# A change to a kernel

A Trainium2 kernel in raw Bass. Each change is traced through the code before it is run; then its result is given, and at the end why.

## The inputs

From the reference program:

~~~python
D_MODEL = 1024
BATCH = 1
SEQ = 256
DEPTH = 1
GRID_W = 64
CTX_LEN = 256
N_MOD = 6
EPS = 1e-6
MLA_HEADS = 4
MLA_Q_RANK = 256
MLA_KV_RANK = 128
MLA_NOPE = 128
MLA_ROPE = 64
MLA_V = 128
MLA_QK = MLA_NOPE + MLA_ROPE
ROPE_AXIS = MLA_ROPE // 2
ROPE_BASE = 10000.0
Q_BLOCK = 128
ML_HEADS = 4
ML_QK = 64
ML_V = 128
ML_CHUNK = 64
CONV_W = 3
FGATE_BIAS_LO = 3.0
FGATE_BIAS_HI = 6.0
MLA_COLS = MLA_Q_RANK + MLA_KV_RANK + MLA_ROPE
ML_COLS = 2 * ML_HEADS * ML_QK + 2 * ML_HEADS * ML_V + 4 * ML_HEADS
IN_COLS = MLA_COLS + ML_COLS
MIX_WIDTH = MLA_HEADS * MLA_V + ML_HEADS * ML_V
PEER_HEADS = 8
N_KEYS = 128
N_EXPERTS = N_KEYS * N_KEYS
PEER_DK = 256
PEER_DKH = PEER_DK // 2
PEER_TOPK = 16
PEER_BLOCK = 128
DEPTH_2 = 2
HEAD_DIM = 64
N_ATTN_HEADS = 8
ATTN_WIDTH = N_ATTN_HEADS * HEAD_DIM
DILATED_PATTERNS = ((128, 1), (512, 4), (2048, 16))
ROPE_THETA = 10000.0
NEG_INF = -1e30
N_DELTA_HEADS = 4
DELTA_DK = 128
DELTA_DV = 128
DELTA_K_WIDTH = N_DELTA_HEADS * DELTA_DK
def setup_inputs(seed=0):
    out = dict(first_inputs(seed))
    for name, value in second_inputs(seed + 1).items():
        if name != "x":
            out[name + "_2"] = value
    return out
def setup_inputs(seed=0):
    import zlib
    import numpy as np
    out = dict(_drawn_inputs(seed))
    spreads = {}
    factors = {'g_norm1': 8.0,
     'g_cq': 8.0,
     'g_ckv': 8.0,
     'g_qn': 8.0,
     'g_kn': 8.0,
     'b_igate': 64.0,
     'g_mlstm': 51.064,
     'g_norm2': 22.992,
     'ffn_conv_b_2': 26.751,
     'dn_norm_w_2': 8.0,
     'norm_pre_mix_2': 4.618,
     'norm_post_mix_2': 7.254,
     'norm_pre_ffn_2': 5.313,
     'norm_post_ffn_2': 7.549}
    for name, (base, spread) in spreads.items():
        noise = np.random.default_rng([zlib.crc32(name.encode()), seed]).standard_normal(out[name].shape)
        drawn = base * np.exp(spread * noise) if base else spread * noise
        out[name] = __import__('jax').numpy.asarray(drawn.astype(out[name].dtype))
    for name, factor in factors.items():
        out[name] = (out[name] * factor).astype(out[name].dtype)
    return out
~~~

## The kernel

This version passes the check below. Parts that the changes do not touch are left out, as marked.

~~~python
from contextlib import ExitStack
import numpy as np
import concourse.bass as bass
from concourse import mybir
F32 = mybir.dt.float32
U32 = mybir.dt.uint32
ALU = mybir.AluOpType
ACT = mybir.ActivationFunctionType
AX = mybir.AxisListType
P = 128
D = 1024
KT = D // P
SEQ, CTX = 256, 256
ALL = SEQ + CTX
EPS = 1e-6
# ... lines 16 to 24 left out
DH = 4
# ... lines 26 to 33 left out
IDENT = 0
TRI = IDENT + P
ONES = TRI + 4 * P
# ... lines 37 to 43 left out
BASE = NCONST
def constants():
# ... lines 46 to 60 left out
    t = np.arange(SEQ)
    diff = t[:, None] - t[None, :]
    count = np.zeros((SEQ, SEQ))
# ... lines 64 to 82 left out
def mlstm_masks():
    t = np.arange(SEQ)
# ... lines 85 to 90 left out
def program(nc, a, out):
    with ExitStack() as ctx:
        sems = {}
        def sem(name):
            if name not in sems:
                sems[name] = ctx.enter_context(nc.semaphore(name))
            return sems[name]
# ... lines 98 to 103 left out
        AR = ctx.enter_context(nc.sbuf_tensor("arena", [P, AR_N], F32))
        PS = ctx.enter_context(nc.psum_tensor("psum", [P, 8, 512], F32))
        def v(at, *dims, of=AR, parts=P):
            n = int(np.prod(dims))
            assert at + n <= of.shape[-1], (at, dims)
            ap = of[0:parts, at:at + n]
            names = "abcd"[:len(dims)]
            if len(dims) == 1:
                return ap
            return ap.rearrange(f"p ({' '.join(names)}) -> p {' '.join(names)}", **dict(zip(names[1:], dims[1:])))
# ... lines 114 to 119 left out
        ident = v(IDENT, P)
        tri = v(TRI, 4, P)
        ones = v(ONES, 2, P)
# ... lines 123 to 149 left out
        QF = v(R8, 2, SEQ)
# ... lines 151 to 161 left out
        MIXT = v(R4, KT, SEQ)
# ... lines 163 to 202 left out
        XTP = v(0, KT, SEQ, of=XT)
# ... lines 204 to 207 left out
        MIX2 = v(BASE + 2048, KT, SEQ)
        V2 = v(BASE + 4096, 2, 512)
        Z2 = v(BASE + 5120, 2, 512)
        CV = v(BASE + 6144, 12, SEQ)
        DQF = v(BASE + 6144, 4, SEQ)
        DKF = v(BASE + 7168, 4, SEQ)
        UU = v(BASE + 8192, 2, 512)
        TQ = v(BASE + 9216, 3, 2, 512)
        C0 = BASE + 12288
        QKR = v(C0, 2, 2, 512)
        RTMP = v(C0 + 2048, 2, 512)
        TI = v(C0, 8, P)
        TU = v(C0 + 1024, 8, P)
# ... lines 221 to 227 stand in the diff
        BROWS = v(C0 + 8192, 2, 4, P)
        AT = v(C0 + 9728, 3, 4, P)
        ETMP = v(C0 + 8192, 2, 2, 3, P)
        EPT = v(C0 + 9728, 2, 2, 3, P)
        QKDT = v(2048, 4, 3, P, of=XT)
        OSLOTS, HELD = 5, 4
        MO = v(C0, 2, D)
        YSQ = v(C0 + 3072, D)
        YG = v(C0, 4, 2, SEQ)
        GU = [v(C0 + 3072, 2, SEQ), v(C0 + 3584, 2, SEQ), v(C0 + 7424, 2, SEQ), v(3072, 2, SEQ, of=XT)]
        GU += [v(C0 + 11264 + 512 * n, 2, SEQ) for n in range(3)] + [v(C0 + 4096 + 512 * n, 2, SEQ) for n in range(4)]
        MON = v(C0 + 6144, 2, D)
        BAC = v(C0 + 12800, SEQ)
        TB = [v(at_, 3, 4, 2 * P) for at_ in (BASE + 2048, C0 + 8192)]
        ASUM = [v(BASE + 5120, 4, P), v(BASE + 5632, 4, P), v(2048, 4, P, of=XT), v(2560, 4, P, of=XT)]
        CB = v(C0 + 2048, 2, 2, SEQ)
        CP1, CP5, CP35, CU2, CU3 = (v(C0 + 6144 + 256 * n, 2, P) for n in range(5))
        ASUM2 = [v(BASE + 3072, 4, P), v(BASE + 3584, 4, P), v(2048, 4, P, of=XT), v(2560, 4, P, of=XT)]
        CVT = [v(at_, 3, 4, 2 * P) for at_ in (BASE + 9216, C0, BASE + 9216)]
        CVB = [v(at_, 2, 2, SEQ) for at_ in (C0 + 6656, C0 + 5120, C0 + 6656)]
        VP1, VP5, VP35, VU2, VU3 = (v(C0 + 11264 + 256 * n, 2, P) for n in range(5))
        V2T = v(C0 + 8192, 3, 4, 2 * P)
        OT12 = [v(C0 + 8192 + 1024 * n, 2, 512) for n in range(2)]
        OT4 = [v(at_, 512) for at_ in (C0 + 10240, BASE + 2048, BASE + 2560, BASE + 3072)]
        OS = [v(BASE + 3584 + 512 * n, 3, P) for n in range(2)]
        COUT = v(BASE + 8192, 2, D)
        CQ1, CQ5, OU2 = v(C0 + 2048, 512), v(C0 + 2560, 512), v(2560, 512, of=XT)
# ... lines 255 to 261 left out
        SS, MS, RS, HALF, MX, SM, RC, MN = (small(32) for _ in range(8))
# ... lines 263 to 276 left out
        DOT = v(2592, 2, PICKS, of=XT)
# ... lines 278 to 301 left out
        def ada_loads(lo, hi):
            for b in range(lo, hi):
                loads.append(lambda n, b=b: [(slot8(n, 512), cols(a["w_ada"][0], b * 512, b * 512 + 512))])
# ... lines 305 to 307 left out
        for b in range(4):
            loads.append(lambda n: [])
        loads.append(lambda n: [])
        def in_loads(lo):
            loads.append(lambda n: [(slot8(n, 512), cols(a["w_in"][0], lo, lo + 512))])
        in_loads(448)
        ada_loads(4, 7)
        loads.append(lambda n: [
# ... lines 316 to 323 left out
        for half in range(2):
            loads.append(lambda n, half=half: [(
                RING[:, n % WSLOTS, 0:4 * D].rearrange("p (k n) -> p k n", k=4),
                a["w_out"][0].rearrange("(k p) n -> p k n", p=P)[:, 4 * half:4 * half + 4, :])])
        for b in range(4):
            loads.append(lambda n, b=b: [(slot8(n, 512), cols(a["w_pq"][0], b * 512, b * 512 + 512))])
# ... lines 330 to 332 left out
        for L in range(DEPTH):
            for lo, hi in WIN2:
                if (L, lo) == (0, 512):
                    loads.append(lambda n: [])
                    continue
                loads.append(lambda n, L=L, lo=lo, hi=hi: [(slot8(n, hi - lo), cols(a["w_in_2"][L], lo, hi))])
            for b in range(2):
                loads.append(lambda n, L=L, b=b: [(slot8(n, 512), cols(a["w_out_2"][L], b * 512, b * 512 + 512))])
            for b in range(FBLK):
                loads.append(lambda n, L=L, b=b: [
# ... lines 343 to 345 left out
        for L in range(DEPTH):
# ... lines 347 to 352 left out
        for n, fn in enumerate(loads):
            count[SLOTS[n]] += 16 * len(fn(SLOTS[n]))
            landed.append(count[SLOTS[n]])
# ... lines 356 to 360 left out
        d_full, d_free, a_full, a_free = sem("d_full"), sem("d_free"), sem("a_full"), sem("a_free")
        block = ctx.enter_context(nc.Block())
        @block.tensor
        def _(pe):
            mm, turn = nc.tensor.matmul, nc.tensor.transpose
            c = {"d": 0, "a": 0, "w": 0}
            def bank_d():
                c["d"] += 1
                if c["d"] > 4:
                    pe.wait_ge(d_free, c["d"] - 4)
                return PS[:, (c["d"] - 1) % 4, :]
            def bank_a():
                c["a"] += 1
                if c["a"] > 4:
                    pe.wait_ge(a_free, c["a"] - 4)
                return PS[:, 4 + (c["a"] - 1) % 4, :]
# ... lines 377 to 383 left out
            LE, NGT, GE, NLT = (tri[:, n, :] for n in range(4))
            ONE, NONE = ones[:, 0, :], ones[:, 1, :]
# ... lines 386 to 415 left out
            def tokens_turned(n):
                pe.wait_ge(sem("hn_ready"), n + 1)
                for h in range(2):
                    o = bank_a()
                    for q in range(4):
                        ins = turn(o[:, q * P:(q + 1) * P], HN[:, n, (4 * h + q) * P:(4 * h + q + 1) * P], ident)
# ... lines 422 to 565 left out
            sums = [[[(1, NONE), (0, NGT)], [(1, NGT)], [(2, LE)], [(2, ONE), (3, LE)]],
# ... lines 567 to 700 left out
            def h2_back(i, bank, ready):
                for h in range(2):
                    o = bank()
                    for q in range(4):
                        ins = turn(o[:, q * P:(q + 1) * P], H2T[i][:, 4 * h + q, :], ident)
# ... lines 706 to 709 left out
            o = bank_a()
# ... lines 711 to 716 left out
            coming = {6: lambda: scores(0, 1), 27: lambda: scores(0, 2), 34: lambda: h2_turned(1), 50: lambda: scores(0, 3),
                      PICKS - 12: lambda: h2_back(1, bank_a, a_full)}
# ... lines 719 to 724 left out
            def transposed(m, i, count):
                pe.wait_ge(sem("hn2_ready"), count)
                for h in range(2):
                    o = bank_a()
                    for q in range(4):
                        ins = turn(o[:, q * P:(q + 1) * P], HN2[:, i, (4 * h + q) * P:(4 * h + q + 1) * P], ident)
# ... lines 731 to 765 left out
            for L in range(DEPTH):
                m = following if L else first
                at["L"].append(m)
# ... lines 769 to 807 left out
                def attend():
# ... lines 809 to 817 left out
                    if 1 <= h <= PAIRS:
                        pe.wait_ge(sem("at_p"), PAIRS * L + h)
                        for e in range(2):
                            o = bank_a()
                            for s in range(3):
                                ins = turn(o[:, s * P:(s + 1) * P], ETMP[:, (h - 1) % 2, e, s, :], ident)
                            ins.then_inc(a_full, 1)
                        turned.append(c["a"])
                    if h >= 2:
                        h -= 2
                        pe.wait_ge(a_free, turned[h])
                        o = bank_a()
# ... lines 830 to 835 left out
                at["mix_w"].append(c["w"])
# ... lines 837 to 847 left out
                for wh in range(2):
                    pe.wait_ge(sem("rot2"), 2 * L + wh + 1)
                    for g in range(2):
                        o = bank_a()
                        for q in range(4):
                            f, i = 2 * g + q // 2, q % 2
                            ins = turn(o[:, q * P:(q + 1) * P], QKR[:, wh, i, f * P:(f + 1) * P], ident)
# ... lines 855 to 865 left out
                o = bank_a()
                for k in range(KT):
                    g = 32 * (k % 4)
                    ins = mm(o[g:g + 32, 0:SEQ], zw[:, k, 488:520], XTP[:, k, :], start=k < 4, stop=k >= 4)
                ins.then_inc(a_full, 1)
                m["ba_groups"] = c["a"]
                def rates():
                    pe.wait_ge(sem("four_ready"), 1)
                    pe.wait_ge(a_free, m["ba_groups"])
                    o = bank_a()
# ... lines 876 to 885 left out
                def decays_spread():
                    pe.wait_ge(d_free, m["gc"])
                    for g in range(2):
                        o = bank_d()
                        for q in range(4):
# ... lines 891 to 896 stand in the diff
                    t1, t2, t4 = (CVT[b][:, n, :, :] for n in range(3))
                    o = bank_d()
                    products(o, 0, 0, 0, w, XTP[:, 0:4, 0:P])
                    products(o, 1, 4, 0, w, XTP[:, 4:8, 0:P]).then_inc(d_full, 1)
                    m["conv"].append(c["d"])
                    o = bank_d()
                    pe.wait_ge(sem("x_sums"), L + 1)
                    products(o, 0, 4, 256, w, ASUM2[3])
                    pe.wait_ge(sem("cv_sums"), 16 * L + 4 * b + 5)
                    products(o, 1, 0, 0, t1, ASUM2[0]).then_inc(d_full, 1)
                    if b == 0:
# ... lines 908 to 913 stand in the diff
                    products(o, 0, 0, 0, t2, ASUM2[1])
                    products(o, 1, 0, 256, w, ASUM2[2]).then_inc(d_full, 1)
                    m["conv"].append(c["d"])
                    o = bank_d()
                    pe.wait_ge(sem("cv_sums"), 16 * L + 4 * b + 8)
                    products(o, 0, 0, 0, t4, XTP[:, 4:8, P:2 * P]).then_inc(d_full, 1)
                    was_read("d")
                    if b < 2:
# ... lines 922 to 951 stand in the diff
                wout = [weights(512), weights(512)]
                piece = iter([(b, 0) for b in range(2)])
                def project():
                    b, i = next(piece)
# ... lines 956 to 960 left out
                for i in range(2):
                    o = bank_a()
                    for h in range(DH):
                        ins = turn(o[:, h * P:(h + 1) * P], ST2[:, i, h:h + 1].to_broadcast([P, P]), ident)
# ... lines 965 to 968 left out
                pe.wait_ge(sem("cv_silu"), 6 * L + 4)
                def by_keys(F):
                    for i, j in ((0, 0), (1, 1), (1, 0)):
                        o = bank_d()
                        for h in range(DH):
# ... lines 974 to 979 left out
                for half in range(2):
                    pe.wait_ge(sem("am_first"), 2 * L + half + 1)
                    o = bank_d()
                    for h in range(DH):
                        ins = turn(o[:, h * P:(h + 1) * P], AM[:, 0, half * 4 + h, :], ident)
# ... lines 985 to 988 left out
                def below(lv, half):
# ... lines 990 to 994 left out
                    o = bank_a()
                    for h in range(DH):
# ... lines 997 to 1006 left out
                for lv in range(1, 6):
                    for half in range(2):
                        pe.wait_ge(a_free, tw[half])
                        o = bank_d()
                        for h in range(DH):
# ... lines 1012 to 1016 left out
                    m["level"].append(c["d"])
                    for half in range(2):
                        pe.wait_ge(d_free, t_done[half])
                        o = bank_a()
                        for h in range(DH):
                            ins = turn(o[:, h * P:(h + 1) * P], TI[:, half * 4 + h, :], ident)
                        ins.then_inc(a_full, 1)
                        below(lv + 1, half)
                for half in range(2):
                    pe.wait_ge(a_free, tw[half])
                    o = bank_d()
                    for h in range(DH):
# ... lines 1029 to 1043 left out
                for g in range(2):
                    pe.wait_ge(d_free, first_done[g])
                    carried.append(pair(g, AT[:, 2, :, :], UU[:, 0, :]))
                o = bank_a()
                for h in range(DH):
# ... lines 1049 to 1052 left out
                for g in range(2):
                    pe.wait_ge(d_free, carried[g])
                    second_done.append(pair(g, TU[:, 4:8, :], TQ[:, 2, 1, :]))
                o = bank_a()
                for h in range(DH):
# ... lines 1058 to 1062 left out
                m["o"].append(c["a"])
                def gated(i):
                    pe.wait_ge(sem("do_gated"), 2 * L + i + 1)
                    o = bank_a()
                    for h in range(DH):
                        ins = turn(o[:, h * P:(h + 1) * P], TQ[:, 0, i, h * P:(h + 1) * P], ident)
# ... lines 1069 to 1094 left out
                at["ffn_w"].append(c["w"])
                for b in range(FBLK):
                    w = weights(512)
                    if b == 0:
                        o2 = [bank_d(), bank_d()]
                        for i in range(2):
# ... lines 1101 to 1103 left out
                            for g in range(2):
                                for wh in range(2):
                                    for k in range(KT):
                                        ins = mm(o2[g][:, wh * SEQ + i * P:wh * SEQ + (i + 1) * P], w[:, k, wh * 256 + g * P:wh * 256 + (g + 1) * P],
# ... lines 1108 to 1186 left out
        def _(sp):
# ... lines 1188 to 1205 left out
            sp.dma_start(ident, a["consts"][:, IDENT:IDENT + P]).then_inc(sem("ident_in"), 16)
# ... lines 1207 to 1238 left out
        def _(pool):
            nc.gpsimd.memset(HALF[:, :], -0.5).then_inc(sem("half"), 1)
            pool.wait_ge(sem("half"), 1)
            norm = iter(range(1, 100))
            def rsqrt(n, lo=0):
                pool.wait_ge(sem("ms_ready"), next(norm))
                nc.gpsimd.tensor_tensor(RS[:, lo:n], MS[:, lo:n], HALF[:, lo:n], ALU.pow).then_inc(sem("rs_ready"), 1)
# ... lines 1246 to 1337 left out
        def _(act):
            af = nc.scalar.activation
            c = {"a": 0}
            def full():
                c["a"] += 1
                act.wait_ge(a_full, c["a"])
                return PS[:, 4 + (c["a"] - 1) % 4, :]
            def squares(jobs):
# ... lines 1346 to 1349 left out
                ins.then_inc(sem("ss_ready"), 1)
            act.wait_ge(sem("cc_in"), 16)
            af(SILC[:, :, :], CCOL[:, :, :], ACT.Silu).then_inc(sem("silu_c"), 1)
# ... lines 1353 to 1355 left out
            ins.then_inc(sem("ss_ready"), 1)
# ... lines 1357 to 1360 left out
            def tokens_scaled(which, e, ready):
                act.drain()
                for k in range(5, KT):
                    af(XTv[:, k, e], XTv[:, k, e], ACT.Identity, scale=MSC[:, k, which:which + 1], bias=MSH[:, k, which:which + 1]).then_inc(sem(ready), 1)
# ... lines 1365 to 1376 left out
            ins.then_inc(sem("ss_ready"), 1)
# ... lines 1378 to 1389 left out
            for f in range(4):
                n = at["ml_qk"][f]
                act.wait_ge(d_full, n)
                act.mul(qkf[f], PS[:, (n - 1) % 4, 0:SEQ if f < 2 else ALL], CONVW[:, f, 1:2]).then_inc(sem("centre_tap"), 1)
# ... lines 1394 to 1406 left out
            for i in range(2):
                o = full()
                af(OML[:, i, :], o, ACT.Sigmoid).then_inc(a_free, 1)
# ... lines 1410 to 1418 left out
            for f in range(4):
                act.wait_ge(d_free, at["ml_qk"][f])
                af(qkf[f], qkf[f], ACT.Silu).then_inc(sem("mconv"), 1)
            act.wait_ge(sem("fx_ready"), 1)
            af(LT1[:, :, :], LT2[:, :, :], ACT.Abs)
            act.drain()
            af(LT1[:, :, :], LT1[:, :, :], ACT.Exp, scale=-1.0).then_inc(sem("lf_exp"), 1)
            act.wait_ge(sem("lf_plus1"), 1)
            af(LT1[:, :, :], LT1[:, :, :], ACT.Ln).then_inc(sem("lf_ln"), 1)
            mla_step = iter(range(10))
            def mla():
# ... lines 1430 to 1433 left out
                if u < 8:
                    o = full()
                    act.wait_ge(sem("mla_max"), u + 1)
                    af(EXPS[:, u % 2, :], o, ACT.Exp, bias=MX[:, u:u + 1], scale=float(QK) ** -0.5, accum_out=SM[:, u:u + 1]).then_inc(a_free, 1)
            mla()
            mla()
            def head_squares(i, hp, o):
                for hh in range(2):
# ... lines 1442 to 1444 left out
                    ins = af(HJUNK, o[:, hh * VD:(hh + 1) * VD], ACT.Square, accum_out=SS[:, 4 * i + h:4 * i + h + 1])
                ins.then_inc(a_free, 1)
                if hp:
                    act.drain().then_inc(sem("ss_ready"), 1)
# ... lines 1449 to 1467 left out
            def pick_exp(k):
# ... lines 1469 to 1471 left out
                af(gw, gw, ACT.Exp).then_inc(sem("best_exp"), 1)
# ... lines 1473 to 1476 left out
            for n, (i, hp) in enumerate(BATCHES):
                act.wait_ge(sem("ml_max"), n + 1)
                for q in range(4):
                    af(TMP[q], TMP[q], ACT.Exp, bias=MX[:, 8 + q:9 + q])
                af(FLO[:, :], FLO[:, :], ACT.Exp).then_inc(sem("ml_exp"), 1)
# ... lines 1482 to 1485 left out
                if n == 2:
                    gated(0)
                    for h in range(2):
                        act.wait_ge(sem("x_ready" if h else "x_half"), 1)
                        e = slice(h * 512, h * 512 + 512)
                        ins = af(XSQ[0][:, e], X[:, 0, e], ACT.Square, accum_out=SS[:, 16 + h:17 + h])
                    ins.then_inc(sem("ss_ready"), 1)
# ... lines 1493 to 1513 left out
            for n in range(2 * PICKS):
# ... lines 1515 to 1537 left out
                af(GELU[:, i, m:m + 1], DOT[:, i, m:m + 1], ACT.Gelu)
# ... lines 1539 to 1549 left out
                act.mul(DIAG[:, j % ND, :], ident, PICKW[:, i, m:m + 1]).then_inc(sem("diag"), 1)
            for L in range(DEPTH):
# ... lines 1552 to 1563 left out
                for wh in range(2):
                    for g in range(2):
                        o = full()
                        act.copy(QKT2[:, wh, 2 * g:2 * g + 2, :], o.rearrange("p (f t) -> p f t", f=2)).then_inc(a_free, 1)
                step = iter(range(ATT_STEPS))
                def attend():
# ... lines 1570 to 1574 left out
                    if h >= 2:
                        o = full()
                        for e in range(2):
                            ins = act.copy(MIX2[e * AD:(e + 1) * AD, h - 2, :], o[e * AD:(e + 1) * AD, e * SEQ:(e + 1) * SEQ])
                        ins.then_inc(a_free, 1)
                    if h < PAIRS:
                        act.wait_ge(sem("at_max"), PAIRS * L + h + 1)
                        for e in range(2):
                            for i in range(2):
                                n = 4 * h + 2 * e + i
                                t = ETMP[:, h % 2, e, i:1 + 2 * i, :]
                                ins = af(t, t, ACT.Exp, bias=MX[:, n:n + 1], accum_out=SM[:, n:n + 1])
                        ins.then_inc(sem("at_exp"), 1)
                attend()
                o = full()
                act.copy(BAC, o[:, 0:SEQ]).then_inc(a_free, 1)
                def silus(lo, hi):
# ... lines 1592 to 1597 stand in the diff
                        for f in range(2):
                            n = 4 * b + 2 * g + f
                            ins = act.mul(CV[:, n, :], CVB[b][:, f, g, :], CW2[:, L, n, 3:4])
                        ins.then_inc(sem("cv_tap"), 1)
                for b in range(3):
# ... lines 1603 to 1619 left out
                    if b == 1:
                        act.wait_ge(sem("sp_in"), L + 1)
                        af(ST2[:, :, :], ST1[:, :, :], ACT.Abs)
                        af(AE[:, :], AB2[:, L, 0:4], ACT.Exp)
                        af(BT[:, :, :], BT[:, :, :], ACT.Exp, scale=-1.0)
                        act.drain()
                        af(ST2[:, :, :], ST2[:, :, :], ACT.Exp, scale=-1.0).then_inc(sem("sp_exp"), 1)
                        attend()
# ... lines 1628 to 1633 stand in the diff
                        o = full()
                        act.copy(TQ[:, wh, i, :], o).then_inc(a_free, 1)
                def z_columns(i):
# ... lines 1637 to 1645 stand in the diff
                act.wait_ge(sem("dec_in"), L + 1)
                af(DEC[:, :, :, :], DEC[:, :, :, :], ACT.Exp).then_inc(sem("dec_exp"), 1)
                z_columns(1)
                for i in range(2):
# ... lines 1650 to 1652 left out
                af(Z2[:, :, :], Z2[:, :, :], ACT.Silu).then_inc(sem("z_silu"), 1)
# ... lines 1654 to 1666 left out
                for i in range(2):
                    o = full()
                    squares([(v(C0 + 3072 + (4 * i + h) * P, P), o[:, h * P:(h + 1) * P], i * 4 + h) for h in range(DH)])
# ... lines 1670 to 1677 left out
                def halves(i, half):
                    for h in range(2):
                        e = slice(h * 512, h * 512 + 512)
                        ins = af(YSQ[:, e], half(h), ACT.Square, accum_out=SS[:, 16 + 2 * i + h:17 + 2 * i + h])
                    ins.then_inc(sem("ss_ready"), 1)
# ... lines 1683 to 1700 left out
                for b in range(FBLK):
# ... lines 1702 to 1708 left out
                    for g in range(2):
# ... lines 1710 to 1715 left out
                        for wh in range(2):
                            f = wh * DFF // P + n
                            src = CB[:, g, wh, :] if b else PS[:, (m["ffn"][n] - 1) % 4, wh * SEQ:(wh + 1) * SEQ]
                            ins = af(YG[:, n % 4, wh, :], src, ACT.Identity, scale=FW2[:, L, f, 2:3], bias=FB2[:, L, f:f + 1])
                        ins.then_inc(sem("ffn_tap"), 1)
                    for n in (2 * b, 2 * b + 1):
                        act.wait_ge(sem("ffn_conv"), 2 * FBLK * L + n + 1)
                        af(YG[:, n % 4, 0, :], YG[:, n % 4, 0, :], ACT.Gelu_apprx_tanh).then_inc(sem("ffn_gelu"), 1)
                def out_squares(i, h, made):
                    e = slice(h * 512, h * 512 + 512)
                    act.wait_ge(sem("out_sums"), 4 * L + made)
                    return af(YSQ[:, e], COUT[:, i, e], ACT.Square, accum_out=SS[:, 16 + 2 * i + h:17 + 2 * i + h])
# ... lines 1728 to 1733 left out
                out_squares(0, 1, 2).then_inc(sem("ss_ready"), 1)
# ... lines 1735 to 1741 left out
                out_squares(1, 0, 4).then_inc(sem("ss_ready"), 1)
                if L + 1 < DEPTH:
                    act.drain()
                    x_squares(1, 4 * L + 8)
        @block.vector
# ... lines 1747 to 1760 stand in the diff
            def rsqrt_of_mean(parts):
                mean_of(parts)
                dve.wait_ge(sem("rs_ready"), c["norm"])
# ... lines 1764 to 1770 left out
            def weighted(b):
# ... lines 1772 to 1774 left out
                ts(acc, w[:, 0, :], SILC[:, 0, 0:1], None, ALU.mult)
# ... lines 1776 to 1793 left out
            def tokens_normed(lo, hi):
                rsqrt_of_mean([(lo, hi, D)])
                for n in range(lo, hi):
                    ts(HN[:, n, :], X[:, n, :] if n < 2 else XC[:, n - 2, :], RS[:, n:n + 1], None, ALU.mult).then_inc(sem("hn_ready"), 1)
            def tokens_scaled(which, e, ready):
                for k in range(5):
                    ts(XTv[:, k, e], XTv[:, k, e], MSC[:, k, which:which + 1], MSH[:, k, which:which + 1], ALU.mult, ALU.add).then_inc(sem(ready), 1)
# ... lines 1801 to 1818 left out
            tt(FOUR, ident[:, 24:32], ident[:, 56:64], ALU.add)
            dve.drain()
            tt(FOUR, FOUR, ident[:, 88:96], ALU.add)
            dve.drain()
            tt(FOUR, FOUR, ident[:, 120:128], ALU.add).then_inc(sem("four_ready"), 1)
# ... lines 1824 to 1832 left out
            for f in range(4):
# ... lines 1834 to 1837 left out
                x = o[:, 0:n * SEQ].rearrange("p (s t) -> p s t", s=n)
                stt(y[:, :, 1:SEQ], x[:, :, 0:SEQ - 1], CONVW[:, f, 0:1], y[:, :, 1:SEQ], ALU.mult, ALU.add)
                dve.drain()
                stt(y[:, :, 0:SEQ - 1], x[:, :, 1:SEQ], CONVW[:, f, 2:3], y[:, :, 0:SEQ - 1], ALU.mult, ALU.add).then_inc(d_free, 1)
# ... lines 1842 to 1864 left out
            dve.wait_ge(sem("rs_ready"), c["norm"])
# ... lines 1866 to 1900 left out
            def mla_probabilities():
                u = next(mla_early, None)
                if u is not None:
# ... lines 1904 to 1906 left out
                    ts(EXPS[:, (u - 1) % 2, :], EXPS[:, (u - 1) % 2, :], RC[:, u - 1:u], None, ALU.mult).then_inc(sem("mla_p"), 1)
            def mla():
                u = next(mla_step)
                if u < 8:
# ... lines 1911 to 1914 left out
                    ts(MX[:, u:u + 1], MN[:, u:u + 1], -float(QK) ** -0.5, None, ALU.mult).then_inc(sem("mla_max"), 1)
# ... lines 1916 to 1921 left out
            ts(LT1[:, :, :], LT1[:, :, :], 1.0, None, ALU.add).then_inc(sem("lf_plus1"), 1)
            ts(LT2[:, :, :], LT2[:, :, :], 0.0, None, ALU.min)
# ... lines 1924 to 1935 left out
            def gate(i):
                dve.wait_ge(sem("rs_ready"), c["norm"])
# ... lines 1938 to 1944 left out
            def h2_end(i):
                dve.wait_ge(sem("rs_ready"), c["norm"])
# ... lines 1947 to 1950 left out
            for n, (i, hp) in enumerate(BATCHES):
                mla_probabilities()
                for hh in range(2):
                    for d in range(2):
                        q = 2 * hh + d
                        o = full()
                        ttr(out=TMP[q], in0=o, in1=MMASK[:, 2 * i + d, :], scale=1.0, scalar=-3e38, op0=ALU.add, op1=ALU.max,
                            accum_out=MN[:, 8 + q:9 + q]).then_inc(d_free, 1)
                dve.drain()
                ts(MX[:, 8:12], MN[:, 8:12], -1.0, None, ALU.mult)
# ... lines 1961 to 1963 left out
                ts(FLO[:, :], FLO[:, :], 88.0, None, ALU.min).then_inc(sem("ml_max"), 1)
# ... lines 1965 to 1973 left out
                for hh in range(2):
                    o = full()
                    for d in range(2):
                        q = 2 * hh + d
                        ins = ttr(out=TMP[q], in0=TMP[q], in1=o, scale=float(MLQK) ** -0.5, scalar=0.0, op0=ALU.mult, op1=ALU.add, accum_out=DEN[:, q:q + 1])
# ... lines 1979 to 1988 left out
                for hh in range(2):
                    ts(COMB[:, hh, :], TMP[2 * hh], RC[:, 8 + 2 * hh:9 + 2 * hh], None, ALU.mult)
# ... lines 1991 to 1995 left out
                if n == 2:
# ... lines 1997 to 2007 left out
                    c["norm"] += 1
                    dve.wait_ge(sem("ss_ready"), c["norm"])
                    ts(MS[:, 0:1], SS[:, 16:17], 1.0 / D, EPS, ALU.mult, ALU.add)
                    dve.drain()
                    stt(MS[:, 0:1], SS[:, 17:18], 1.0 / D, MS[:, 0:1], ALU.mult, ALU.add).then_inc(sem("ms_ready"), 1)
# ... lines 2013 to 2033 left out
            def search(k):
# ... lines 2035 to 2048 left out
                ts(pa, pu, 4, None, ALU.logical_shift_right)
# ... lines 2050 to 2052 left out
                ts(pa, pu, TOPK - 1, None, ALU.bitwise_and)
# ... lines 2054 to 2080 left out
            def pre_norm(i, loads):
                dve.wait_ge(sem("nw_in0"), 16 * loads)
                tt(HN2[:, i, :], X[:, i, :], NW[:, 0, :], ALU.mult)
                rsqrt_of_mean([(i, i + 1, D)])
                dve.drain()
# ... lines 2086 to 2092 stand in the diff
                weighted_by_gain()
                dve.wait_ge(sem("rs_ready"), c["norm"])
                dve.drain()
                stt(X[:, i, :], MON[:, i, :], RS[:, i:i + 1], X[:, i, :], ALU.mult, ALU.add).then_inc(sem("x_ready"), 1)
# ... lines 2097 to 2107 left out
            def add_row(n):
# ... lines 2109 to 2113 left out
                if n in opened:
                    ts(ACC, row, w, None, ALU.mult).then_inc(sem("v_added"), 1)
# ... lines 2116 to 2141 left out
            for n in range(2 * PICKS):
# ... lines 2143 to 2169 left out
                if n == AHEAD - 4:
                    dve.wait_ge(sem("rs_ready"), c["norm"])
                    ts(HN2[:, 0, :], HN2[:, 0, :], RS[:, 0:1], None, ALU.mult).then_inc(sem("hn2_ready"), 1)
                dve.wait_ge(sem(f"u_row{n % NU}"), 16 * (n // NU + 1))
                dve.drain()
                ttr(out=DOTJ[n >= UNIT], in0=UROWS[n % NU], in1=h2, scale=1.0, scalar=0.0, op0=ALU.mult, op1=ALU.add,
                    accum_out=DOT[:, i, m:m + 1]).then_inc(sem("u_used"), 1)
# ... lines 2177 to 2195 left out
            for L in range(DEPTH):
# ... lines 2197 to 2211 left out
                def token_sums(sums, turned, done):
                    dve.wait_ge(a_free, turned)
                    s1, s2, s3, s4 = sums
# ... lines 2215 to 2248 left out
                for i in range(2):
# ... lines 2250 to 2253 left out
                    for wh in range(2):
                        o = full().rearrange("p (h f e) -> p h f e", h=AH, f=2)
                        r = RTMP[:, wh, :].rearrange("p (h f e) -> p h f e", h=AH, f=2)
                        q = QKR[:, wh, i, :]
# ... lines 2258 to 2262 left out
                        ins = tt(q, q, RTMP[:, wh, :], ALU.add)
# ... lines 2264 to 2266 left out
                def probabilities():
                    h = next(early, None)
                    if h is not None:
# ... lines 2270 to 2273 left out
                        for e in range(2):
                            for i in range(2):
                                t = ETMP[:, h % 2, e, i:1 + 2 * i, :]
                                ins = ts(t, t, RC[:, n + 2 * e + i:n + 2 * e + i + 1], None, ALU.mult)
                        ins.then_inc(sem("at_p"), 1)
                def attend():
                    h = next(step)
                    if h < PAIRS:
                        n = 4 * h
                        for e in range(2):
                            o = full()
                            for i in range(2):
                                seg, m = slice(i * P, (1 + 2 * i) * P), n + 2 * e + i
                                ins = ttr(out=ETMP[:, h % 2, e, i:1 + 2 * i, :].rearrange("p s q -> p (s q)"), in0=o[:, seg], in1=v(DILM + i * P, (i + 1) * P),
                                          scale=float(AD) ** -0.5, scalar=-3e38, op0=ALU.add, op1=ALU.max, accum_out=MN[:, m:m + 1])
                            ins.then_inc(d_free, 1)
                        dve.drain()
                        ts(MX[:, n:n + 4], MN[:, n:n + 4], -1.0, None, ALU.mult).then_inc(sem("at_max"), 1)
# ... lines 2292 to 2298 left out
                def convolved_group(g):
                    dve.wait_ge(sem("cv_tap"), 6 * L + g + 1)
                    for s in range(1, 4):
                        for f in range(2):
                            y = CV[:, 2 * g + f, s:SEQ]
                            ins = stt(y, CVB[g // 2][:, f, g % 2, 0:SEQ - s], CW2[:, L, 2 * g + f, 3 - s:4 - s], y, ALU.mult, ALU.add)
# ... lines 2305 to 2309 left out
                for b in range(3):
# ... lines 2311 to 2320 left out
                    if b == 1:
                        dve.wait_ge(sem("sp_exp"), L + 1)
                        ts(ST2[:, :, :], ST2[:, :, :], 1.0, None, ALU.add).then_inc(sem("sp_plus1"), 1)
                        ts(ST1[:, :, :], ST1[:, :, :], 0.0, None, ALU.max)
                        ts(BT[:, :, :], BT[:, :, :], 1.0, None, ALU.add)
# ... lines 2326 to 2333 left out
                    last_sums(cb[:, :, 1, 0:P], cb[:, :, 0, P:SEQ], cb[:, :, 1, P:SEQ], sem("cv_added"))
# ... lines 2335 to 2346 left out
                for T in (TI, TU):
                    ins = copy(T[:, :, :], bcast(ident, 1, [P, 8, P]))
# ... lines 2349 to 2356 left out
                for g in range(2):
                    o = full().rearrange("p (h i j) -> p h i j", h=2, i=2)
                    for hh in range(2):
                        h = 2 * g + hh
                        stt(DEC[:, h, 0, :], o[:, hh, 0, :], GC[:, 0, h:h + 1], v(DECM, P), ALU.subtract, ALU.subtract)
                        stt(DEC[:, h, 1, :], o[:, hh, 1, :], GC[:, 1, h:h + 1], v(DECM, P), ALU.subtract, ALU.subtract)
                        ins = ts(DEC[:, h, 2, :], o[:, hh, 1, :], GC[:, 0, h:h + 1], None, ALU.subtract)
# ... lines 2364 to 2373 stand in the diff
                dve.drain()
                tt(ST2[:, :, :], ST1[:, :, :], key_rates, ALU.mult).then_inc(sem("bt_ready"), 1)
                dve.wait_ge(a_free, m["tq"][1])
                for i in range(2):
                    for h in range(DH):
                        e = TQ[:, 2, i, h * P:(h + 1) * P]
                        ins = ts(e, e, ST1[:, i, h:h + 1], None, ALU.mult)
                ins.then_inc(sem("vb_ready"), 1)
                projected()
                dve.wait_ge(a_free, m["brows"])
# ... lines 2384 to 2392 left out
                for half in range(2):
                    tt(AM[:, 0, 4 * half:4 * half + 4, :], AT[:, half, :, :], bcast(level[:, 0, :], 1, [P, DH, P]), ALU.mult).then_inc(sem("am_first"), 1)
                for half in range(2):
                    tt(AM[:, 1, 4 * half:4 * half + 4, :], AT[:, half, :, :], bcast(level[:, 1, :], 1, [P, DH, P]), ALU.mult).then_inc(sem("am_second"), 1)
                projected()
                dve.drain()
                for lv in range(7):
                    if lv == 3:
                        dve.wait_ge(sem("dnw_in"), 16)
                        dve.wait_ge(sem("z_silu"), L + 1)
                        z = Z2[:, :, :].rearrange("p i (h e) -> p (i h) e", h=DH)
                        tt(z, z, bcast(DNW[:, L, :], 1, [P, 2 * DH, P]), ALU.mult)
# ... lines 2405 to 2434 left out
                    tt(TQ[:, 2, 1, e], TQ[:, 2, 1, e], o[:, 0:2 * P], ALU.subtract).then_inc(d_free, 1)
                for e in pairs:
                    o = full()
                    copy(UU[:, 1, e], o[:, 0:2 * P]).then_inc(d_free, 1)
# ... lines 2439 to 2445 stand in the diff
                        e = slice(h * P, (h + 1) * P)
                        ins = stt(TQ[:, 0, i, e], PS[:, 4 + (n - 1) % 4, e], RS[:, 4 * i + h:4 * i + h + 1], Z2[:, i, e], ALU.mult, ALU.mult)
                    ins.then_inc(sem("do_gated"), 1)
                    dve.drain().then_inc(a_free, 1)
# ... lines 2450 to 2466 left out
                def column_sums(b):
# ... lines 2468 to 2482 left out
                    tt(CB[:, :, 1, P:SEQ], CU3, CP5, ALU.add)
                    o = full()
                    tt(CB[:, :, 0, P:SEQ], CU3, o[:, 0:2 * P].rearrange(part, g=2), ALU.subtract).then_inc(d_free, 1)
# ... lines 2486 to 2521 left out
                def convolved(b, g):
# ... lines 2523 to 2525 left out
                    for s in range(1, 3):
                        for wh in range(2):
                            f = wh * DFF // P + n
                            y = YG[:, n % 4, wh, s:SEQ]
                            x = CB[:, g, wh, 0:SEQ - s] if b else o[:, wh * SEQ:(wh + 1) * SEQ - s]
# ... lines 2531 to 2594 left out
def kernel(**inputs):
# ... lines 2596 to 2621 left out
    out = nc.dram_tensor("out_0", (1, SEQ, D), F32, kind="ExternalOutput").ap()
# ... lines 2623 to 2625 left out
~~~

## The check

Each version is built for the chip and then run in the instruction-level simulator with its race detector on. The run must end, and the outputs must be finite and agree with the reference within bounds. A version can fail by a data race, a semaphore race, a deadlock, NaN or inf, wrong values, a read of memory that it has not written, or a refusal by the build. The simulator fills memory that was never written with NaN and refuses most reads of bytes that still belong to an earlier tile.

## Change 1, to the kernel above

~~~diff
--- before.py
+++ after.py
@@ -221,7 +221,6 @@
         TW = v(C0 + 2048, 8, 64)
         SIDES = [slice(0, 64), slice(64, P)]
         QKT2 = v(C0 + 3072, 2, 4, SEQ)
-        QKSQ = v(C0 + 3072, 8, SEQ)
         MO1 = v(0, 2, D, of=XT)
         AM = v(C0 + 3072, 2, 8, P)
         DEC = v(C0 + 5120, 4, 3, P)
@@ -891,6 +890,15 @@
                             h, i = 2 * g + q // 2, q % 2
                             ins = turn(o[:, q * P:(q + 1) * P], GC[:, i, h:h + 1].to_broadcast([P, P]), ident)
                         ins.then_inc(d_full, 1)
+                m["tq"] = []
+                def columns_turned(wh):
+                    pe.wait_ge(sem("cv_silu"), 6 * L + 2 * wh + 2)
+                    for i in range(2):
+                        o = bank_a()
+                        for h in range(DH):
+                            ins = turn(o[:, h * P:(h + 1) * P], CV[:, wh * 4 + h, i * P:(i + 1) * P], ident)
+                        ins.then_inc(a_full, 1)
+                        m["tq"].append(c["a"])
                 m["conv"] = []
                 for b in range(3):
                     w = weights(512)
@@ -908,6 +916,7 @@
                         rates()
                     attend()
                     if b == 2:
+                        columns_turned(0)
                         decays_summed()
                     o = bank_d()
                     pe.wait_ge(sem("cv_sums"), 16 * L + 4 * b + 7)
@@ -922,30 +931,13 @@
                         attend()
                     else:
                         decays_spread()
-                m["tq"] = []
-                def columns_turned(wh):
-                    pe.wait_ge(sem("cv_silu"), 6 * L + 2 * wh + 2)
-                    for i in range(2):
-                        o = bank_a()
-                        for h in range(DH):
-                            ins = turn(o[:, h * P:(h + 1) * P], CV[:, wh * 4 + h, i * P:(i + 1) * P], ident)
-                        ins.then_inc(a_full, 1)
-                        m["tq"].append(c["a"])
                 def z_columns(i):
                     o = bank_a()
                     for k in range(KT):
                         ins = mm(o, XTP[:, k, i * P:(i + 1) * P], zw[:, k, 0:512], start=k == 0, stop=k == KT - 1)
                     ins.then_inc(a_full, 1)
-                def squares_summed():
-                    pe.wait_ge(sem("dn_squares"), 4 * L + 4)
-                    o = bank_d()
-                    for f in range(8):
-                        for i in range(2):
-                            n = f // DH * 8 + i * DH + f % DH
-                            ins = mm(o[:, n:n + 1], QKSQ[:, f, i * P:(i + 1) * P], ones[:, 0, 0:1], start=True, stop=True)
-                    ins.then_inc(d_full, 1)
+                columns_turned(1)
                 z_columns(0)
-                squares_summed()
                 columns_turned(2)
                 z_columns(1)
                 was_read("a", 3)
@@ -1592,6 +1584,14 @@
                     for g in range(lo, hi):
                         act.wait_ge(sem("cv_done"), 6 * L + g + 1)
                         af(CV[:, 2 * g:2 * g + 2, :], CV[:, 2 * g:2 * g + 2, :], ACT.Silu).then_inc(sem("cv_silu"), 1)
+                def column_squares(wh):
+                    for i in range(2):
+                        o = full()
+                        for h in range(DH):
+                            n = wh * 8 + i * 4 + h
+                            act.drain()
+                            ins = af(v(C0 + 3072 + n * P, P), o[:, h * P:(h + 1) * P], ACT.Square, accum_out=SS[:, n:n + 1])
+                        ins.then_inc(a_free, 1)
                 def taps(b):
                     act.wait_ge(sem("cv_added"), 4 * L + b + 2)
                     for g in range(2):
@@ -1628,6 +1628,8 @@
                         act.wait_ge(sem("sp_plus1"), L + 1)
                         af(ST2[:, :, :], ST2[:, :, :], ACT.Ln).then_inc(sem("sp_ln"), 1)
                         silus(0, 2)
+                    if b == 2:
+                        column_squares(0)
                 silus(2, 4)
                 def columns_turned(wh):
                     for i in range(2):
@@ -1637,9 +1639,8 @@
                     o = full()
                     act.copy(Z2[:, i, :], o).then_inc(a_free, 1)
                 taps(2)
-                act.drain()
-                for g in range(4):
-                    af(QKSQ[:, 2 * g:2 * g + 2, :], CV[:, 2 * g:2 * g + 2, :], ACT.Square).then_inc(sem("dn_squares"), 1)
+                column_squares(1)
+                act.drain().then_inc(sem("ss_ready"), 1)
                 silus(4, 6)
                 z_columns(0)
                 columns_turned(2)
@@ -1747,14 +1748,14 @@
         def _(dve):
             tt, ts, stt, ttr = nc.vector.tensor_tensor, nc.vector.tensor_scalar, nc.vector.scalar_tensor_tensor, nc.vector.tensor_tensor_reduce
             copy = nc.vector.tensor_copy
-            c = {"d": 0, "norm": 0, "sums": 0}
+            c = {"d": 0, "norm": 0}
             def full():
                 c["d"] += 1
                 dve.wait_ge(d_full, c["d"])
                 return PS[:, (c["d"] - 1) % 4, :]
             def mean_of(parts):
                 c["norm"] += 1
-                dve.wait_ge(sem("ss_ready"), c["norm"] - c["sums"])
+                dve.wait_ge(sem("ss_ready"), c["norm"])
                 for lo, hi, width in parts:
                     ins = ts(MS[:, lo:hi], SS[:, lo:hi], 1.0 / width, EPS, ALU.mult, ALU.add)
                 ins.then_inc(sem("ms_ready"), 1)
@@ -2086,7 +2087,7 @@
                 ts(HN2[:, i, :], HN2[:, i, :], RS[:, i:i + 1], None, ALU.mult).then_inc(sem("hn2_ready"), 1)
             def post_norm(i, weighted_by_gain):
                 c["norm"] += 1
-                dve.wait_ge(sem("ss_ready"), c["norm"] - c["sums"])
+                dve.wait_ge(sem("ss_ready"), c["norm"])
                 ts(MS[:, i:i + 1], SS[:, 16 + 2 * i:17 + 2 * i], 1.0 / D, EPS, ALU.mult, ALU.add)
                 dve.drain()
                 stt(MS[:, i:i + 1], SS[:, 17 + 2 * i:18 + 2 * i], 1.0 / D, MS[:, i:i + 1], ALU.mult, ALU.add).then_inc(sem("ms_ready"), 1)
@@ -2364,10 +2365,10 @@
                     ins.then_inc(d_free, 1)
                 dve.drain().then_inc(sem("dec_in"), 1)
                 c["norm"] += 1
-                c["sums"] += 1
-                ts(MS[:, 0:16], full()[:, 0:16], EPS, None, ALU.add).then_inc(sem("ms_ready"), 1)
-                dve.drain()
-                ts(MS[:, 16:24], MS[:, 0:8], EPS * P, None, ALU.mult).then_inc(d_free, 1)
+                dve.wait_ge(sem("ss_ready"), c["norm"])
+                ts(MS[:, 0:16], SS[:, 0:16], EPS, None, ALU.add).then_inc(sem("ms_ready"), 1)
+                dve.drain()
+                ts(MS[:, 16:24], MS[:, 0:8], EPS * P, None, ALU.mult)
                 key_rates = RS[:, 8:16].rearrange("p (i h) -> p i h", i=2)
                 dve.wait_ge(sem("rs_ready"), c["norm"])
                 tt(ST1[:, :, :], BT[:, :, :], key_rates, ALU.mult)
@@ -2439,7 +2440,7 @@
                 for i in range(2):
                     n = m["o"][i]
                     c["norm"] += 1
-                    dve.wait_ge(sem("ss_ready"), c["norm"] - c["sums"])
+                    dve.wait_ge(sem("ss_ready"), c["norm"])
                     stt(MS[:, 4 * i:4 * i + 4], SS[:, 4 * i:4 * i + 4], 1.0 / P, MS[:, 16 + 4 * i:20 + 4 * i], ALU.mult, ALU.add).then_inc(sem("ms_ready"), 1)
                     dve.wait_ge(sem("rs_ready"), c["norm"])
                     for h in range(DH):
~~~

### Trace

1. The hunks in order.
- The name `QKSQ` (C0+3072, 8×256) goes.
- PE: `m["tq"] = []` and `columns_turned` move ahead of the conv loop.
- PE: `columns_turned(0)` is added at b == 2, using two a-banks.
- PE: `squares_summed` (one d-bank, sem `dn_squares`) goes, and `columns_turned(1)` is put before `z_columns(0)`.
- ACT: `column_squares(wh)` is new. It reads a-banks, writes junk at C0+3072+n*128 and `SS[:, n]`, and increments `a_free`.
- ACT: `column_squares(0)` runs at b == 2. `column_squares(1)` and a drain that increments `ss_ready` replace the `QKSQ` squares.
- DVE: `c["sums"]` goes from `mean_of` and `post_norm`.
- DVE: MS[0:16] is now made from SS after an `ss_ready` wait, and one `full()` and one `d_free` increment go.
- DVE: the output norms wait on plain `c["norm"]`.

2. Does the a-bank order agree between PE and ACT? From b == 2 on, PE takes two banks for `columns_turned(0)`, two for (1), one for z 0, two for (2) and one for z 1. ACT drains two in `column_squares(0)`, two in `column_squares(1)`, one in `z_columns(0)`, two in `columns_turned(2)` and one in `z_columns(1)`. The sequences match, each ACT tile reaches its `a_free` increment, and the attend banks of b == 2 precede on PE. The lines inside `decays_summed` are left out, so nothing is rested on them.

3. Do the new transposes wait for something that depends on them? With L = 0, `columns_turned(0)` waits `cv_silu` ≥ 2. ACT gives that in `silus(0, 2)` at b == 1. `columns_turned(1)` waits for 4, given by `silus(2, 4)`, which stands before `taps(2)` and `column_squares(1)`. `columns_turned(2)` waits for 6, given by `silus(4, 6)` after `column_squares(1)`, whose input PE has already produced. No cycle shows in these lines.

4. Does the d-bank count still agree? PE loses one `bank_d()` and one `d_full` increment. DVE loses one `full()` and one `d_free` increment. Both disappear after the decay groups, so later indices shift together.

5. Is the norm count right? Formerly this norm had no `ss_ready` increment, and `c["sums"]` subtracted one per layer. Now ACT gives one increment per layer here, from a drain following all 16 squares. `ss_ready` ≥ `c["norm"]` is then met by that drain, and the later norms return to equality. The count closes.

6. Is the SS layout the same? The old column was `n = f // DH * 8 + i * DH + f % DH`; the new one is `wh * 8 + i * 4 + h`. For f = 5, i = 1 both give 8+4+1 = 13. The turned tile has tokens on partitions and 128 features along the free dimension, so `accum_out` sums over one head's features, which is the same number as before.

7. Does the junk overlap something live? It spans C0+3072 to C0+5120: n = 0 covers C0+3072..3200, n = 15 ends at C0+5120. `CVT[1]` ends at C0+3072, and `CVB[1]` begins at C0+5120. `QKT2` holds these bytes. `column_squares(0)` waits on an `a_full` that PE raises after the b == 2 attend. The Trainium skill's TensorE page says matmuls complete in program order, so earlier reads of `QKT2` are over. Whether scores remain afterwards depends on the left-out `ATT_STEPS`; the printed attend calls end at b == 2.

8. Who uses `m["tq"]`? The only printed consumer is DVE:
`dve.wait_ge(a_free, m["tq"][1])`
followed by `e = TQ[:, 2, i, h * P:(h + 1) * P]` and `ts(e, e, ST1[:, i, h:h + 1], ...)`. Before the change, only `columns_turned(2)` appended in the printed PE code. Index 0 was its i = 0 bank and index 1 its i = 1 bank, so the wait covered both ACT copies into `TQ[:, 2]`.

9. What does index 1 hold now? Let the a-count before `columns_turned(0)` be A. Call 0 appends A+1, A+2. Call 1 appends A+3, A+4 if nothing between takes an a-bank. z 0 takes A+5. Call 2 appends A+6, A+7. So `m["tq"][1]` is A+2, which is the second tile of `column_squares(0)`. The copies into `TQ[:, 2, 0]` and `TQ[:, 2, 1]` free banks A+6 and A+7. The wait lags by five.

10. Does another wait on DVE close that gap? Before the scaling, DVE waits `ss_ready`, raised by ACT's drain after `column_squares(1)`, then `rs_ready`, which follows from Pool's pow. Both lie behind ACT at about A+4. After the drain ACT still has `silus(4, 6)`, `z_columns(0)` (A+5) and `columns_turned(2)` with `act.copy(TQ[:, wh, i, :], o)`. ACT's wait on `dec_in` comes after those copies, but it orders ACT after DVE, not DVE after the copies. The decay `full()` waits concern PE work issued before `columns_turned(1)`. The wait on `m["brows"]` stands after the scaling.

11. Does PE hold DVE back indirectly? `decays_spread()` is issued in the b == 2 trip, before `columns_turned(1)`. DVE's last `d_full` wait is met there, and the removed `full()` of `squares_summed` was itself issued before `columns_turned(2)`. DVE therefore can reach the eight `ts` on `TQ[:, 2]` while PE is still on z 0. The ACT write of `TQ[:, 2, i]` and the DVE read and write of the same bytes stand unordered: 512 fp32 per partition for each i.

12. Could it show first as NaN or a hang? The bytes are those of `CVT[0]`/`CVT[2]` slot 2, written earlier, so they are finite. The wait target A+2 is passed by ACT before the `ss_ready` drain that DVE waits for first, so it cannot hang. Wrong values would follow, since the scale would be overwritten by the copy, but the detector meets the unordered pair first.

13. Weighing: counts, banks, SS columns and junk space hold in the printed lines. The stale index `m["tq"][1]` leaves ACT's copy into `TQ[:, 2]` and DVE's in-place scaling unordered on every schedule. The forecast is a data race.

Verdict before the run: it fails with a data race (chance of passing: 4 in 100).

### Result

The version failed with a data race.

~~~text
RaceCondition: Single-core race (core 0)
READ(arena) without proper synchronization with prior op WRITE(arena) which is Activation instruction #976, but this READ is only synchronized with Activation instructions through #972.
Prior Instruction I-10024 : ACT TensorCopy wait:S[a_full]>=110 out=[dt.float32@arena_set+14096:[[28248, 128], [1, 512]]] in=[dt.float32@psum_set+2560:[[4096, 128], [1, 512]]]  update:S[a_free]++1
Current Instruction I-13302 : DVE TensorScalarPtr wait:S[a_free]>=106 out=[dt.float32@arena_set+14096:[[28248, 128], [1, 128]]] in=[dt.float32@arena_set+14096:[[28248, 128], [1, 128]], dt.float32@small_set+1184:[[1280, 128], [1, 1]]] op0=AluOpType.mult reverse0=False op1=AluOpType.bypass reverse1=False apply_transpose=False is_tensor_scalar_addr=False is_scalar_tensor_tensor=False is_tensor_tensor_scan=False negate_second_output=False 
~~~

## Trying a fix

Step 9 found this fault. Its A is 104: DVE waits `a_free` >= 106, `m["tq"][1]`, while the prior ACT copy waits `a_full` >= 110 and the second copy uses 111. The repair must name 111, the last entry of `m["tq"]`.

~~~diff
--- before.py
+++ after.py
@@ -2375,5 +2375,5 @@
                 dve.drain()
                 tt(ST2[:, :, :], ST1[:, :, :], key_rates, ALU.mult).then_inc(sem("bt_ready"), 1)
-                dve.wait_ge(a_free, m["tq"][1])
+                dve.wait_ge(a_free, m["tq"][-1])
                 for i in range(2):
                     for h in range(DH):
~~~

The last entry of `m["tq"]` is the bank of the i = 1 copy, so its `a_free` increment follows both ACT writes of `TQ[:, 2]`. ACT reaches it before its `dec_in` wait, and DVE has raised `dec_in` already, so no cycle appears. No count or space changes. What remains is a hidden second fault, such as a left-out reader of `m["tq"]` or of the bytes now used for squares. Chance of passing: 88 in 100.

The patched version passed the check.

The run confirms that waiting for the last entry of `m["tq"]` orders the in-place scaling after both copies, and that no second fault shows in the simulator; the patched version was not run on a chip. The patch cures the fault, adds no more order than the scaling of both halves needs, and takes back no part of the change. No other printed line indexes this list.

## Why change 1 failed

The deciding rule, from the message and the code, is that an access to bytes that another engine has written earlier in the intended order needs a wait, direct or through other waits, that can be met only once the writing instruction has finished. Before the change only `columns_turned(2)` filled the list, so index 1 meant its second bank. The Trainium skill's architecture page calls unsynchronised access a real hazard: a chip could scale stale bytes or have the scaled ones overwritten (not run).

The trace in hindsight. The forecast was right. Steps 8 to 11 decided it: the old meaning of index 1, its new value, and the lack of another order between the copies and the scaling. Step 9 rested on the condition "if nothing between takes an a-bank"; the distance from 106 to 110 settles that nothing did. Step 7 left the later use of `QKT2` to the unprinted `ATT_STEPS`; the patched version reported no race there. Wrong values, named in step 12, were not shown by the run.

To carry over. When a change adds or moves calls that append semaphore counts to a list, recompute every index into that list and check that the count it yields cannot be reached before the last access that the wait must cover has finished, unless another wait gives that order.
